# A change to a kernel

A Trainium2 kernel in Tile. Each change is traced through the code before it is run; then its result is given, and at the end why.

## The inputs

From the reference program:

~~~python
D_MODEL = 1024
BATCH = 1
SEQ = 256
DEPTH = 2
PLE_DIM = 256
N_MIXERS = 2
D_FF = 2816
FFN_HALF = 0.5
MLA_HEADS = 16
MLA_Q_RANK = 512
MLA_KV_RANK = 256
MLA_NOPE = 64
MLA_ROPE = 32
MLA_V = 64
ROPE_THETA = 10000.0
FOX_HEADS = 16
FOX_HEAD_DIM = 64
Q_BLOCK = 128
EPS = 1e-6
N_MLA_LAYERS = (DEPTH + N_MIXERS - 1) // N_MIXERS
N_FOX_LAYERS = DEPTH // N_MIXERS
kernel_name = "hybrid_mla_fox_macaron_ple"
_drawn_inputs = setup_inputs
def setup_inputs(seed: int = 0) -> dict:
    key = jax.random.key(seed)
    ks = iter(jax.random.split(key, 40))
    def dense(shape, fan_in):
        return jax.random.normal(next(ks), shape, jnp.float32) * (fan_in ** -0.5)
    def gain(shape):
        return 1.0 + 0.1 * jax.random.normal(next(ks), shape, jnp.float32)
    x = jax.random.normal(next(ks), (BATCH, SEQ, D_MODEL), jnp.float32)
    p = jax.random.normal(next(ks), (DEPTH, BATCH, SEQ, PLE_DIM), jnp.float32)
    positions = jnp.broadcast_to(jnp.arange(SEQ, dtype=jnp.int32), (BATCH, SEQ))
    na, nf = N_MLA_LAYERS, N_FOX_LAYERS
    fox_in = 3 * FOX_HEADS * FOX_HEAD_DIM + FOX_HEADS
    return {
        "x": x,
        "p": p,
        "positions": positions,
        "g_ffn1": gain((DEPTH, D_MODEL)),
        "g_mix": gain((DEPTH, D_MODEL)),
        "g_ffn2": gain((DEPTH, D_MODEL)),
        "g_ple": gain((DEPTH, D_MODEL)),
        "ffn1_w_in": dense((DEPTH, D_MODEL, 2 * D_FF), D_MODEL),
        "ffn1_w_out": dense((DEPTH, D_FF, D_MODEL), D_FF),
        "ffn2_w_in": dense((DEPTH, D_MODEL, 2 * D_FF), D_MODEL),
        "ffn2_w_out": dense((DEPTH, D_FF, D_MODEL), D_FF),
        "ple_w_proj": dense((DEPTH, PLE_DIM, D_MODEL), PLE_DIM),
        "ple_w_gate": dense((DEPTH, D_MODEL, D_MODEL), D_MODEL),
        "mla_w_in": dense((na, D_MODEL, MLA_Q_RANK + MLA_KV_RANK + MLA_ROPE), D_MODEL),
        "mla_g_q_lat": gain((na, MLA_Q_RANK)),
        "mla_w_uq": dense((na, MLA_Q_RANK, MLA_HEADS * (MLA_NOPE + MLA_ROPE)), MLA_Q_RANK),
        "mla_g_kv_lat": gain((na, MLA_KV_RANK)),
        "mla_w_ukv": dense((na, MLA_KV_RANK, MLA_HEADS * (MLA_NOPE + MLA_V)), MLA_KV_RANK),
        "mla_g_qn": gain((na, MLA_NOPE + MLA_ROPE)),
        "mla_g_kn": gain((na, MLA_NOPE + MLA_ROPE)),
        "mla_w_o": dense((na, MLA_HEADS * MLA_V, D_MODEL), MLA_HEADS * MLA_V),
        "fox_w_in": dense((nf, D_MODEL, fox_in), D_MODEL),
        "fox_b_f": jax.random.uniform(next(ks), (nf, FOX_HEADS), jnp.float32, 1.0, 4.0),
        "fox_g_qn": gain((nf, FOX_HEAD_DIM)),
        "fox_g_kn": gain((nf, FOX_HEAD_DIM)),
        "fox_w_o": dense((nf, FOX_HEADS * FOX_HEAD_DIM, D_MODEL), FOX_HEADS * FOX_HEAD_DIM),
    }
def setup_inputs(seed=0):
    import zlib
    import numpy as np
    out = dict(_drawn_inputs(seed))
    spreads = {}
    factors = {'mla_g_q_lat': 3.313,
     'mla_g_qn': 3.42,
     'mla_g_kn': 3.447,
     'fox_g_qn': 3.148,
     'fox_g_kn': 2.779}
    for name, (base, spread) in spreads.items():
        noise = np.random.default_rng([zlib.crc32(name.encode()), seed]).standard_normal(out[name].shape)
        drawn = base * np.exp(spread * noise) if base else spread * noise
        out[name] = __import__('jax').numpy.asarray(drawn.astype(out[name].dtype))
    for name, factor in factors.items():
        out[name] = (out[name] * factor).astype(out[name].dtype)
    return out
~~~

## The kernel

This version passes the check below. Parts that the changes do not touch are left out, as marked.

~~~python
import math
from contextlib import ExitStack
import concourse.bass as bass
import concourse.tile as tile
from concourse import mybir
from concourse._compat import with_exitstack
from concourse.masks import make_identity
F32 = mybir.dt.float32
F32R = mybir.dt.float32r
I32 = mybir.dt.int32
AF = mybir.ActivationFunctionType
ALU = mybir.AluOpType
AX = mybir.AxisListType
P = 128
S = 256
D = 1024
KD = D // P
FF = 2816
KF = FF // P
EPS = 1e-6
NEG = -1e30
HALF = 0.5
HEADS = 16
NOPE = 64
ROPE = 32
QK = NOPE + ROPE
VD = 64
QR = 512
KVR = 256
THETA = 10000.0
FIELDS = 2048
PIECE = 1024
class Weights:
    def __init__(self, nc, raw, split, ahead):
# ... lines 35 to 52 stand in the diff
            hi = self.split.tile([P, PIECE], F32R, name="whi", tag="whi")
# ... lines 54 to 61 stand in the diff
        while self.next_split <= min(u, len(self.units) - 1):
            while self.next_load <= min(self.next_split + 2, len(self.units) - 1):
                self._load(self.next_load)
                self.next_load += 1
            self._split(self.next_split)
            self.next_split += 1
    def get(self):
        u = self.next_use
        self.next_use += 1
        self.prefetch(u + self.ahead)
        pieces = self.tiles.pop(u)
        def block(k):
            for k0, n, h, low in pieces:
                if k0 <= k < k0 + n:
                    return h[:, k - k0, :], low[:, k - k0, :]
        return block
@with_exitstack
def trunk(ctx: ExitStack, tc: tile.TileContext, a: dict, out: bass.AP):
    nc = tc.nc
    PSUM = bass.MemoryType.PSUM
    const = ctx.enter_context(tc.tile_pool(name="const", bufs=1))
    act = ctx.enter_context(tc.tile_pool(name="act", bufs=2))
    stat = ctx.enter_context(tc.tile_pool(name="stat", bufs=2))
    raw = ctx.enter_context(tc.tile_pool(name="raw", bufs=3))
    split = ctx.enter_context(tc.tile_pool(name="split", bufs=6))
    psa = ctx.enter_context(tc.tile_pool(name="psa", bufs=2, space=PSUM))
    psb = ctx.enter_context(tc.tile_pool(name="psb", bufs=4, space=PSUM))
    def pa():
        return psa.tile([P, 1024], F32, name="pa", tag="pa")
    def pb():
        return psb.tile([P, 512], F32, name="pb", tag="pb")
    w = Weights(nc, raw, split, 2)
    def ffn_units(w_in, w_out):
# ... lines 95 to 108 stand in the diff
    FOX_V = 2 * HEADS * 64
    FOX_COLS = 3 * HEADS * 64 + HEADS
# ... lines 111 to 118 stand in the diff
            o_units(a["mla_w_o"][0])
# ... lines 120 to 136 stand in the diff
        nc.tensor.matmul(ps, lhsT=hi, rhs=x[:, k, 1, :], start=False, stop=False, skip_group_check=True)
        nc.tensor.matmul(ps, lhsT=lo, rhs=x[:, k, 0, :], start=False, stop=stop, skip_group_check=True)
    def mm_x(ps, wt, x, k, tt, start, stop):
        t = slice(tt * P, (tt + 1) * P)
# ... lines 141 to 156 stand in the diff
    grope = const.tile([P, 2, ROPE], F32, name="grope")
    nc.scalar.dma_start(grope[:, 0, :], a["mla_g_qn"][0, NOPE:].partition_broadcast(P))
    nc.scalar.dma_start(grope[:, 1, :], a["mla_g_kn"][0, NOPE:].partition_broadcast(P))
    bfb = const.tile([P, HEADS], F32, name="bfb")
    nc.scalar.dma_start(bfb, a["fox_b_f"][0].partition_broadcast(P))
    ident = const.tile([P, P], F32, name="ident")
    make_identity(nc, ident)
    mean_d = const.tile([P, P], F32, name="mean_d")
# ... lines 165 to 172 left out
    mask = const.tile([P, 2 * P], F32, name="mask")
    nc.gpsimd.memset(mask, 0.0)
    nc.gpsimd.affine_select(
        out=mask[:, P:], in_=mask[:, P:], compare_op=ALU.is_ge, fill=NEG, base=0, pattern=[[-1, P]], channel_multiplier=1
    )
# ... lines 178 to 197 stand in the diff
        t = stat.tile([P, n], F32, name=f"rs_t{n}", tag=f"rs_t{n}", bufs=1)
        xh = stat.tile([P, n], F32, name=f"rs_x{n}", tag=f"rs_x{n}", bufs=1)
        nc.vector.tensor_scalar(o.bitcast(I32), x.bitcast(I32), -0.5, 1597463007.0, op0=ALU.mult, op1=ALU.add)
        nc.vector.tensor_scalar(xh, x, -0.5, None, op0=ALU.mult)
        for _ in range(3):
            tt_op(t, o, o, ALU.mult)
            tt_op(t, t, xh, ALU.mult)
            nc.vector.scalar_tensor_tensor(o, t, 1.5, o, op0=ALU.add, op1=ALU.mult)
    h = const.tile([P, KD, S], F32, name="h")
    class Norm:
        def __init__(self, which, layer):
            self.which, self.layer = which, layer
            self.x = act.tile([P, KD, 2, S], F32R, name="xa", tag="xa")
            self.acc = None
        def chunk(self, dp):
            for c in (2 * dp, 2 * dp + 1):
                g = gain(self.which, self.layer, c)
                nc.scalar.activation(self.x[:, c, 0, :], h[:, c, :], AF.Copy, scale=g)
                nc.vector.scalar_tensor_tensor(
                    self.x[:, c, 1, :], h[:, c, :], g, self.x[:, c, 0, :].bitcast(F32), op0=ALU.mult, op1=ALU.subtract
                )
# ... lines 219 to 225 stand in the diff
            tt_op(ss, self.acc[:, 0, :], self.acc[:, 1, :], ALU.add)
            return ss
        def spread(self):
            ss = self.total()
            ms = pb()
            nc.tensor.matmul(ms[:, :S], lhsT=mean_d, rhs=ss, start=True, stop=True)
            x = stat.tile([P, S], F32, name="ms", tag="ms", bufs=1)
            nc.vector.tensor_scalar(x, ms[:, :S], EPS, None, op0=ALU.add)
            r = stat.tile([P, S], F32, name="r", tag="r")
            rsqrt(x, S, r)
            return r
        def by_token(self):
            ss = self.total()
            ms = pb()
            for tt in range(2):
                nc.tensor.matmul(
                    ms[:, tt : tt + 1], lhsT=ss[:, tt * P : (tt + 1) * P], rhs=mean_d[:, 0:1], start=True, stop=True
                )
            x = stat.tile([P, 2], F32, name="mst", tag="mst", bufs=1)
            nc.vector.tensor_scalar(x, ms[:, :2], EPS, None, op0=ALU.add)
            return x
    def two(r):
        return r.unsqueeze(1).broadcast_to([P, 2, S])
    def ffn(norm, after, fpool):
        x = norm.x
        hid = fpool.tile([P, KF, 2, S], F32R, name="hid", tag="hid", bufs=1)
# ... lines 252 to 270 stand in the diff
            hf = fpool.tile([P, 2, S], F32, name="hf", tag="hf")
# ... lines 272 to 293 stand in the diff
            sp = pb()
            nc.tensor.matmul(sp[:, :P], lhsT=qt[:dk, hd, :P], rhs=kt[:dk, hd, :P], start=True, stop=True)
            nc.tensor.matmul(sp[:, P : 3 * P], lhsT=qt[:dk, hd, P:], rhs=kt[:dk, hd, :], start=True, stop=True)
            sm = pool.tile([P, 3 * P], F32, name="sm", tag="sm", bufs=3)
            mx = pool.tile([P, 8], F32, name="mx", tag="mx", bufs=4)
            for tt, (c0, c1) in enumerate(((0, P), (P, 3 * P))):
# ... lines 300 to 308 left out
            for tt, (c0, c1) in enumerate(((0, P), (P, 3 * P))):
                sc = 1.0 if rq is None else rq[:, tt, hd : hd + 1]
# ... lines 311 to 316 left out
            tp = pb()
            for c in range(3):
                nc.tensor.transpose(tp[:, c * P : (c + 1) * P], sm[:, c * P : (c + 1) * P], ident)
            pt = pool.tile([P, 3 * P], F32, name="pt", tag="pt", bufs=4)
# ... lines 321 to 331 left out
        for n in range(2):
            nc.tensor.matmul(
                op[n * 64 : n * 64 + 64, P:S], lhsT=v[:, 1, 2 * j + n, :], rhs=pts[n][:, S:],
                start=False, stop=True, skip_group_check=True,
# ... lines 336 to 357 stand in the diff
        for hd in range(2):
            for tt in range(2):
                nc.tensor.transpose(tp[:dk, hd, tt * P : (tt + 1) * P], src[:, tt, hd, :], ident)
        if scale is None:
            nc.vector.tensor_copy(t[:dk], tp[:dk])
# ... lines 363 to 366 left out
    def rope_tables(pool):
# ... lines 368 to 373 left out
        for tt in range(2):
# ... lines 375 to 379 left out
        def parts(v):
            got = []
# ... lines 382 to 406 left out
        for x, pr, sg in ((a2, p2, 1.0), (a1, p1, 1.0), (kk, pc, -1.0)):
# ... lines 408 to 414 left out
        nc.scalar.activation(sn, hi, AF.Sin, scale=0.5)
# ... lines 416 to 422 left out
        for j in range(2):
            g1 = grope[:, j, :R2].unsqueeze(1).broadcast_to([P, 2, R2])
            g2 = grope[:, j, R2:].unsqueeze(1).broadcast_to([P, 2, R2])
            tt_op(rope_t[:, :, 2 * j, :R2], cs, g1, ALU.mult)
# ... lines 427 to 484 stand in the diff
        skv, rh = rs[:, :2], rs[:, 2:]
        nc.vector.scalar_tensor_tensor(s2, skv, 1.0 / QK, skv, op0=ALU.mult, op1=ALU.mult)
        nc.vector.scalar_tensor_tensor(pe2, rh, 1.0 / QK, rh, op0=ALU.mult, op1=ALU.mult)
# ... lines 488 to 494 stand in the diff
        tt_op(kr, kr, kb, ALU.add)
        tt_op(kr, kr, rh.unsqueeze(2).broadcast_to([P, 2, ROPE]), ALU.mult)
        v = pool.tile([P, 2, HEADS, VD], F32, name="v", tag="v", bufs=1)
# ... lines 498 to 504 stand in the diff
                for k in range(4):
                    mm_x(qp[:, tt, :384], wt(k), zt, k, tt, start=(k == 0), stop=(k == 3))
            wt = w.get()
            kvp = pa().rearrange("p (t c) -> p t c", t=2)
# ... lines 509 to 513 left out
            qn = pool.tile([P, 2, 4, QK], F32, name="qn", tag="qn")
            kn = pool.tile([P, 2, 4, QK], F32, name="kn", tag="kn")
            ms = pool.tile([P, 2, 2, 4], F32, name="msq", tag="msq")
            rk = pool.tile([P, 2, 2, 4], F32, name="rk", tag="rk")
            scr = pool.tile([P, 768], F32, name="scr", tag="scr", bufs=2)
# ... lines 519 to 524 left out
            scr = pool.tile([P, 768], F32, name="scr", tag="scr", bufs=2)
# ... lines 526 to 538 left out
            ks = pool.tile([P, 2, 4], F32, name="ks", tag="ks")
# ... lines 540 to 547 left out
            ra = pool.tile([P, 2, 4, ROPE], F32, name="ra", tag="ra", bufs=1)
            rb = pool.tile([P, 2, 4, ROPE], F32, name="rb", tag="rb", bufs=1)
            tc4 = rope_t[:, :, 0, :].unsqueeze(2).broadcast_to([P, 2, 4, ROPE])
            ts4 = rope_t[:, :, 1, :].unsqueeze(2).broadcast_to([P, 2, 4, ROPE])
            tt_op(ra, qn[:, :, :, NOPE:], tc4, ALU.mult)
# ... lines 553 to 564 stand in the diff
        AUG = HD + 2
        def group(n):
            ps = pa().rearrange("p (t c) -> p t c", t=2)
            for kh in range(2):
                wt = w.get()
                for tt in range(2):
                    for k in range(4):
                        mm_x(ps[:, tt, :n], wt(k), x, kh * 4 + k, tt, start=(kh + k == 0), stop=(kh == 1 and k == 3))
            return ps
        v = pool.tile([P, 2, HEADS, VD], F32, name="v", tag="v", bufs=1)
        o = act.tile([P, KD, 2, S], F32R, name="xa", tag="xa")
        vf = group(272)
        xt = norm.by_token()
        r = pool.tile([P, 2], F32, name="fr", tag="fr", bufs=1)
        rsqrt(xt, 2, r)
        ex = pool.tile([P, 2], F32, name="fex", tag="fex", bufs=1)
        nc.vector.tensor_scalar(ex, xt, EPS, None, op0=ALU.mult)
        def values(ps, h0, n):
            for tt in range(2):
                nc.scalar.activation(
                    v[:, tt, h0 : h0 + n, :], ps[:, tt, : n * VD].rearrange("p (h c) -> p h c", h=n), AF.Copy, scale=r[:, tt : tt + 1]
                )
        def tmp(name):
            return pool.tile([P, 2, HEADS], F32, name=name, tag=name, bufs=1)
        fl, t, s, q, m, cum, ncum = (tmp(f"f{j}") for j in range(7))
        for tt in range(2):
# ... lines 591 to 595 left out
        nc.scalar.activation(t, t, AF.Tanh, scale=0.5)
# ... lines 597 to 607 left out
        cp = pb()
        nc.tensor.matmul(cp[:, :HEADS], lhsT=upper, rhs=m[:, 0, :], start=True, stop=True)
        nc.tensor.matmul(cp[:, HEADS : 2 * HEADS], lhsT=ones, rhs=m[:, 0, :], start=True, stop=False)
        nc.tensor.matmul(cp[:, HEADS : 2 * HEADS], lhsT=upper, rhs=m[:, 1, :], start=False, stop=True)
# ... lines 612 to 653 stand in the diff
            nc.scalar.dma_start(pn[:, tt, :], a["p"][i, 0, tt * P : (tt + 1) * P, :])
        pt = act.tile([P, 2, 2, S], F32R, name="pt_in", tag="pt_in", bufs=1)
        tp = pb().rearrange("p (k t) -> p k t", k=2)
        for k in range(2):
            for tt in range(2):
                nc.tensor.transpose(tp[:, k, tt * P : (tt + 1) * P], pn[:, tt, k * P : (k + 1) * P], ident)
# ... lines 660 to 662 left out
    def ple(norm, pt, after, pool):
        x = norm.x
        wt = w.get()
        pr = []
        for q in range(2):
            ps = pa().rearrange("p (b t) -> p b t", b=4)
            for b in range(4):
                for k in range(2):
                    c = (4 * q + b) * P
                    mm_w(ps[:, b, :], wt(k), slice(c, c + P), pt, k, start=(b % 2 == 0 and k == 0), stop=(k == 1))
            pr.append(ps)
        r = None
        for dp in range(4):
            wt = w.get()
            gp = pb().rearrange("p (b t) -> p b t", b=2)
            for kh in range(2):
                for b in range(2):
                    for k in range(kh * 4, kh * 4 + 4):
                        mm_w(gp[:, b, :], wt(k), slice(b * P, (b + 1) * P), x, k, start=(k == 0 and b == 0), stop=(k == KD - 1))
            if r is None:
                r = norm.spread()
            gt = pool.tile([P, 2, S], F32, name="gt", tag="gt")
            tt_op(gt, gp, two(r), ALU.mult)
            nc.scalar.activation(gt, gt, AF.Sigmoid)
# ... lines 687 to 701 stand in the diff
        for c in range(2):
            for tt in range(2):
                nc.tensor.transpose(
                    tp[:, c, tt * P : (tt + 1) * P], xn[:, tt, (2 * dp + c) * P : (2 * dp + c + 1) * P], ident
# ... lines 706 to 711 stand in the diff
            ffn(norm, nxt, pool)
            if i == 0:
                rope_tables(pool)
        norm = nxt
        with tc.tile_pool(name=f"mix_{i}", bufs=2, reuse_waits="tile") as pool:
            lazy = Lazy(Norm, 2, i)
            (mla if i == 0 else fox)(norm, lazy, pool)
            norm = lazy.norm
        pt = p_parts(i)
        nxt = Norm(3, i)
# ... lines 722 to 730 stand in the diff
    def chunk(self, dp):
        if self.norm is None:
            n, which, layer = self.make
            self.norm = n(which, layer)
        self.norm.chunk(dp)
# ... lines 736 to 759 left out
~~~

## The check

Each version is built for the chip and then run in the instruction-level simulator with its race detector on. The run must end, and the outputs must be finite and agree with the reference within bounds. A version can fail by a data race, a semaphore race, a deadlock, NaN or inf, wrong values, a read of memory that it has not written, or a refusal by the build. The simulator fills memory that was never written with NaN and refuses most reads of bytes that still belong to an earlier tile. Tile gives a tile its slot at its first write; tiles of one tag take their slots in the order in which the code first writes them, while other ready work may be reordered; a deadlock over slots is found when the kernel is built. The race detector takes semaphore waits and drains, with what follows from them, as order. Queue order serves between TensorE's matmuls and transposes, except in the row-tile case below; on another engine it does not order a compute instruction's write after an earlier compute instruction's read, whatever the distance. It also counts as data races, when nothing orders them, two engines on one PSUM bank and 32-partition quadrant, reads included; two matmuls from different row tiles of one tiling mode into one bank and quadrant; and two Pool instructions in which different Q7 cores both read or both write the same 16 partitions, the cores being counted from each operand's start partition. A wait on an engine's compute instruction covers its earlier compute instructions. Most reads of SBUF or PSUM bytes last written under another tensor's name are refused, padding included.

## Change 1, to the kernel above

~~~diff
--- before.py
+++ after.py
@@ -35,18 +35,25 @@
         self.nc, self.raw, self.split, self.ahead = nc, raw, split, ahead
         self.units, self.tiles, self.next_load, self.next_split, self.next_use = [], {}, 0, 0, 0
         self.loaded = {}
-    def add(self, src, piece_axis=None):
+    def add(self, *src):
         self.units.append(src)
     def _load(self, u):
-        src = self.units[u]
-        k, c = src.shape[0] // P, src.shape[1]
+        k, c = self.units[u][0].shape[0] // P, sum(src.shape[1] for src in self.units[u])
         raw = self.raw.tile([P, FIELDS], F32, name="raw", tag="raw")
         view = raw[:, : k * c].rearrange("p (k c) -> p k c", k=k)
-        self.nc.sync.dma_start(view, src.rearrange("(k p) c -> p k c", p=P))
+        step = k if u else 2
+        for k0 in range(0, k, step):
+            c0 = 0
+            for src in self.units[u]:
+                c1 = c0 + src.shape[1]
+                rows = src[k0 * P : (k0 + step) * P, :]
+                self.nc.sync.dma_start(view[:, k0 : k0 + step, c0:c1], rows.rearrange("(k p) c -> p k c", p=P))
+                c0 = c1
         self.loaded[u] = (view, k, c)
     def _split(self, u):
         view, k, c = self.loaded.pop(u)
         per = max(1, PIECE // c) if k * c > PIECE else k
+        step = per if u else 2
         pieces = []
         for k0 in range(0, k, per):
             n = min(per, k - k0)
@@ -54,8 +61,11 @@
             lo = self.split.tile([P, PIECE], F32R, name="wlo", tag="wlo")
             h = hi[:, : n * c].rearrange("p (k c) -> p k c", k=n)
             low = lo[:, : n * c].rearrange("p (k c) -> p k c", k=n)
-            self.nc.scalar.copy(h, view[:, k0 : k0 + n, :])
-            self.nc.vector.tensor_tensor(low, view[:, k0 : k0 + n, :], h.bitcast(F32), op=ALU.subtract)
+            for j in range(0, n, step):
+                part = slice(j, min(j + step, n))
+                whole = view[:, k0 + part.start : k0 + part.stop, :]
+                self.nc.scalar.copy(h[:, part, :], whole)
+                self.nc.vector.tensor_tensor(low[:, part, :], whole, h[:, part, :].bitcast(F32), op=ALU.subtract)
             pieces.append((k0, n, h, low))
         self.tiles[u] = pieces
     def prefetch(self, u):
@@ -95,14 +105,14 @@
         for f in range(KF // 2):
             w.add(w_in[:, f * 256 : (f + 1) * 256])
             w.add(w_in[:, FF + f * 256 : FF + (f + 1) * 256])
+        for dp in range(4):
+            for k0 in range(0, KF, 8):
+                w.add(w_out[k0 * P : min(k0 + 8, KF) * P, dp * 256 : (dp + 1) * 256])
+    def o_units(w_o):
         for half in range(2):
-            for k0 in range(0, KF, 4):
-                n = min(4, KF - k0)
-                w.add(w_out[k0 * P : (k0 + n) * P, half * 512 : (half + 1) * 512])
-    def o_units(w_o):
-        for kh in range(2):
-            for half in range(2):
-                w.add(w_o[kh * 512 : (kh + 1) * 512, half * 512 : (half + 1) * 512])
+            w.add(w_o[:512, half * 512 : (half + 1) * 512])
+        for k in (4, 6):
+            w.add(w_o[k * P : (k + 2) * P, :])
     def halves(m, c0, c1):
         for kh in range(2):
             w.add(m[kh * 512 : (kh + 1) * 512, c0:c1])
@@ -111,8 +121,10 @@
     for i in range(2):
         ffn_units(a["ffn1_w_in"][i], a["ffn1_w_out"][i])
         if i == 0:
-            halves(a["mla_w_in"][0], 0, QR)
-            halves(a["mla_w_in"][0], QR, QR + KVR + ROPE)
+            mw = a["mla_w_in"][0]
+            for c in range(3):
+                w.add(mw[:, c * 256 : (c + 1) * 256])
+            w.add(mw[:, QR + KVR :], mw[:, : P - ROPE])
             for g in range(4):
                 w.add(a["mla_w_uq"][0][:, g * 384 : (g + 1) * 384])
                 w.add(a["mla_w_ukv"][0][:, g * 512 : (g + 1) * 512])
@@ -120,17 +132,22 @@
         else:
             fw = a["fox_w_in"][0]
             halves(fw, FOX_V + 768, FOX_COLS)
-            for g in range(2):
-                halves(fw, g * 512, (g + 1) * 512)
-                halves(fw, 1024 + g * 512, 1024 + (g + 1) * 512)
-                if g == 0:
-                    halves(fw, FOX_V, FOX_V + 384)
-                    halves(fw, FOX_V + 384, FOX_V + 768)
+            for g in range(4):
+                w.add(fw[:, g * 256 : (g + 1) * 256])
+                w.add(fw[:, 1024 + g * 256 : 1024 + (g + 1) * 256])
+                if g < 2:
+                    halves(fw, FOX_V + g * 384, FOX_V + (g + 1) * 384)
             o_units(a["fox_w_o"][0])
         ffn_units(a["ffn2_w_in"][i], a["ffn2_w_out"][i])
         w.add(a["ple_w_proj"][i])
-        for g in range(4):
-            w.add(a["ple_w_gate"][i][:, g * 256 : (g + 1) * 256])
+        pg = a["ple_w_gate"][i]
+        if i == 0:
+            for g in range(4):
+                w.add(pg[:, g * 256 : (g + 1) * 256])
+        else:
+            for kh in range(2):
+                for half in range(2):
+                    w.add(pg[kh * 512 : (kh + 1) * 512, half * 512 : (half + 1) * 512])
     def mm_w(ps, wt, cols, x, k, start, stop):
         hi, lo = wt[0][:, cols], wt[1][:, cols]
         nc.tensor.matmul(ps, lhsT=hi, rhs=x[:, k, 0, :], start=start, stop=False, skip_group_check=True)
@@ -141,16 +158,21 @@
         nc.tensor.matmul(ps, lhsT=x[:, k, 0, t], rhs=wt[0], start=start, stop=False, skip_group_check=True)
         nc.tensor.matmul(ps, lhsT=x[:, k, 0, t], rhs=wt[1], start=False, stop=False, skip_group_check=True)
         nc.tensor.matmul(ps, lhsT=x[:, k, 1, t], rhs=wt[0], start=False, stop=stop, skip_group_check=True)
+    grow1 = const.tile([16, P], F32, name="grow1")
+    nc.scalar.dma_start(grow1, a["g_ffn1"].rearrange("l (k p) -> (l k) p", p=P))
     xn = raw.tile([P, FIELDS], F32, name="raw", tag="raw").rearrange("p (t d) -> p t d", t=2)
-    for tt in range(2):
-        nc.scalar.dma_start(xn[:, tt, :], a["x"][0, tt * P : (tt + 1) * P, :])
-    grow = const.tile([68, P], F32, name="grow")
+    for dp in range(4):
+        c = slice(dp * 256, (dp + 1) * 256)
+        nc.scalar.dma_start(xn[:, :, c], a["x"][0, :, c].rearrange("(t p) c -> p t c", p=P))
+    w.prefetch(0)
+    grow = const.tile([58, P], F32, name="grow")
     nc.vector.memset(grow, 0.0)
-    for t, name in enumerate(("g_ffn1", "g_mix", "g_ffn2", "g_ple")):
+    for t, name in enumerate(("g_mix", "g_ffn2", "g_ple")):
         nc.scalar.dma_start(grow[t * 16 : (t + 1) * 16, :], a[name].rearrange("l (k p) -> (l k) p", p=P))
     for t, name in enumerate(("mla_g_qn", "mla_g_kn", "fox_g_qn", "fox_g_kn")):
-        nc.scalar.dma_start(grow[64 + t : 65 + t, : a[name].shape[1]], a[name])
-    w.prefetch(0)
+        nc.scalar.dma_start(grow[48 + t : 49 + t, : a[name].shape[1]], a[name])
+    nc.scalar.dma_start(grow[52:56, :], a["mla_g_q_lat"].rearrange("l (k p) -> (l k) p", p=P))
+    nc.scalar.dma_start(grow[56:58, :], a["mla_g_kv_lat"].rearrange("l (k p) -> (l k) p", p=P))
     pos_i = const.tile([P, 2], I32, name="pos_i")
     for tt in range(2):
         nc.scalar.dma_start(pos_i[:, tt : tt + 1], a["positions"][0, tt * P : (tt + 1) * P].unsqueeze(1))
@@ -178,20 +200,15 @@
     invf = const.tile([P, ROPE // 2], F32, name="invf")
     for j in range(ROPE // 2):
         nc.gpsimd.memset(invf[:, j : j + 1], float(THETA ** (-2.0 * j / ROPE)))
-    gvec = const.tile([P, 68], F32, name="gvec")
-    gps = pb()
-    nc.tensor.transpose(gps[:, :68], grow, ident[:68, :68])
-    nc.vector.tensor_copy(gvec, gps[:, :68])
+    gvec = const.tile([P, 74], F32, name="gvec")
+    def gains(rows, n, c):
+        gps = pb()
+        nc.tensor.transpose(gps[:, :n], rows, ident[:n, :n])
+        nc.vector.tensor_copy(gvec[:, c : c + n], gps[:, :n])
+    gains(grow1, 16, 0)
     def gain(which, layer, k):
         j = which * 16 + layer * 8 + k
         return gvec[:, j : j + 1]
-    qsc = const.tile([P, 2], F32, name="qsc")
-    nc.vector.memset(qsc[:, 0:1], QK**-0.5)
-    nc.vector.memset(qsc[:, 1:2], 1.0)
-    for j, (c, sc) in enumerate(((64, QK**-0.5), (66, VD**-0.5))):
-        nc.vector.scalar_tensor_tensor(
-            qsc[:NOPE, j : j + 1], gvec[:NOPE, c : c + 1], sc, gvec[:NOPE, c + 1 : c + 2], op0=ALU.mult, op1=ALU.mult
-        )
     def tt_op(o, x, y, op):
         nc.vector.tensor_tensor(o, x, y, op=op)
     def rsqrt(x, n, o):
@@ -219,7 +236,7 @@
             sq = stat.tile([P, 2, S], F32, name="sq", tag="sq")
             nc.scalar.activation(sq, h[:, 2 * dp : 2 * dp + 2, :], AF.Square)
             if self.acc is not None:
-                tt_op(sq, sq, self.acc, ALU.add)
+                nc.gpsimd.tensor_tensor(sq, sq, self.acc, op=ALU.add)
             self.acc = sq
         def total(self):
             ss = stat.tile([P, S], F32, name="ss", tag="ss", bufs=1)
@@ -252,19 +269,24 @@
         r = rh = None
         for f in range(KF // 2):
             ps = pa().rearrange("p (u b t) -> p u b t", u=2, b=2)
-            for u in range(2):
-                wt = w.get()
-                for kh in range(2):
+            def part(u, wt, ks):
+                for k in ks:
                     for b in range(2):
-                        for k in range(kh * 4, kh * 4 + 4):
-                            mm_w(
-                                ps[:, u, b, :], wt(k), slice(b * P, (b + 1) * P), x, k,
-                                start=(k == 0 and b == 0), stop=(k == KD - 1),
-                            )
-                if r is None:
-                    r = norm.spread()
-                    rh = stat.tile([P, S], F32, name="rh", tag="rh")
-                    nc.vector.tensor_scalar(rh, r, HALF, None, op0=ALU.mult)
+                        mm_w(
+                            ps[:, u, b, :], wt(k), slice(b * P, (b + 1) * P), x, k,
+                            start=(k == 0 and b == 0), stop=(k == KD - 1),
+                        )
+            if f == 0:
+                wg, wu = w.get(), w.get()
+                for ks in (range(6), range(6, KD)):
+                    part(0, wg, ks)
+                    part(1, wu, ks)
+                r = norm.spread()
+                rh = stat.tile([P, S], F32, name="rh", tag="rh")
+                nc.vector.tensor_scalar(rh, r, HALF, None, op0=ALU.mult)
+            else:
+                for u in range(2):
+                    part(u, w.get(), range(KD))
             gt = fpool.tile([P, 2, S], F32, name="gt", tag="gt")
             tt_op(gt, ps[:, 0], two(r), ALU.mult)
             nc.scalar.activation(gt, gt, AF.Silu)
@@ -272,22 +294,21 @@
             tt_op(hf, gt, ps[:, 1], ALU.mult)
             nc.scalar.copy(hid[:, 2 * f : 2 * f + 2, 0, :], hf)
             tt_op(hid[:, 2 * f : 2 * f + 2, 1, :], hf, hid[:, 2 * f : 2 * f + 2, 0, :].bitcast(F32), ALU.subtract)
-        for half in range(2):
-            ps = pa().rearrange("p (b t) -> p b t", b=4)
-            for k0 in range(0, KF, 4):
+        for dp in range(4):
+            ps = pb().rearrange("p (b t) -> p b t", b=2)
+            for k0 in range(0, KF, 8):
                 wt = w.get()
-                for k in range(min(4, KF - k0)):
-                    for b in range(4):
+                for k in range(min(8, KF - k0)):
+                    for b in range(2):
                         mm_w(
                             ps[:, b, :], wt(k), slice(b * P, (b + 1) * P), hid, k0 + k,
-                            start=(k0 + k == 0 and b % 2 == 0), stop=(k0 + k == KF - 1),
+                            start=(k0 + k == 0 and b == 0), stop=(k0 + k == KF - 1),
                         )
-            for dp in range(2):
-                ot = fpool.tile([P, 2, S], F32, name="ot", tag="ot")
-                tt_op(ot, ps[:, 2 * dp : 2 * dp + 2, :], two(rh), ALU.mult)
-                c = slice(half * 4 + 2 * dp, half * 4 + 2 * dp + 2)
-                tt_op(h[:, c, :], h[:, c, :], ot, ALU.add)
-                after.chunk(half * 2 + dp)
+            ot = fpool.tile([P, 2, S], F32, name="ot", tag="ot")
+            tt_op(ot, ps, two(rh), ALU.mult)
+            c = slice(2 * dp, 2 * dp + 2)
+            tt_op(h[:, c, :], h[:, c, :], ot, ALU.add)
+            after.chunk(dp)
     def attend(pool, qt, kt, dk, v, rq, o, j):
         pts = []
         for hd in range(2):
@@ -336,22 +357,34 @@
             )
         nc.scalar.copy(o[:, j, 0, :], op[:, :S])
         tt_op(o[:, j, 1, :], op[:, :S], o[:, j, 0, :].bitcast(F32), ALU.subtract)
-    def out_proj(o, after):
-        ps = [pa().rearrange("p (b t) -> p b t", b=4) for _ in range(2)]
-        for kh in range(2):
+    class OutProj:
+        def __init__(self, o, after):
+            self.o, self.after = o, after
+            self.ps = [pa().rearrange("p (b t) -> p b t", b=4) for _ in range(2)]
+        def mm(self, wt, k, j, cols):
+            mm_w(
+                self.ps[j // 4][:, j % 4, :], wt, slice(cols, cols + P), self.o, k, start=(k == 0 and j % 2 == 0), stop=(k == KD - 1)
+            )
+        def first(self):
             for half in range(2):
                 wt = w.get()
                 for k in range(4):
                     for b in range(4):
-                        mm_w(
-                            ps[half][:, b, :], wt(k), slice(b * P, (b + 1) * P), o, kh * 4 + k,
-                            start=(kh == 0 and k == 0 and b % 2 == 0), stop=(kh == 1 and k == 3),
-                        )
-                if kh == 1:
-                    for dp in range(2):
-                        c = slice(half * 4 + 2 * dp, half * 4 + 2 * dp + 2)
-                        tt_op(h[:, c, :], h[:, c, :], ps[half][:, 2 * dp : 2 * dp + 2, :], ALU.add)
-                        after.chunk(half * 2 + dp)
+                        self.mm(wt(k), k, half * 4 + b, b * P)
+        def rest(self):
+            wt = w.get()
+            for k in range(2):
+                for j in range(KD):
+                    self.mm(wt(k), 4 + k, j, j * P)
+            wt = w.get()
+            for dp in range(4):
+                for k in range(2):
+                    for j in (2 * dp, 2 * dp + 1):
+                        self.mm(wt(k), 6 + k, j, j * P)
+                c = slice(2 * dp, 2 * dp + 2)
+                b = 2 * (dp % 2)
+                tt_op(h[:, c, :], h[:, c, :], self.ps[dp // 2][:, b : b + 2, :], ALU.add)
+                self.after.chunk(dp)
     def heads_t(pool, src, dk, name, scale):
         t = pool.tile([P, 2, S], F32, name=name, tag=name)
         tp = pb().rearrange("p (h t) -> p h t", h=2)
@@ -427,58 +460,76 @@
             tt_op(rope_t[:, :, 2 * j, R2:], cs, g2, ALU.mult)
             nc.vector.scalar_tensor_tensor(rope_t[:, :, 2 * j + 1, :R2], sn, -1.0, g2, op0=ALU.mult, op1=ALU.mult)
             tt_op(rope_t[:, :, 2 * j + 1, R2:], sn, g1, ALU.mult)
+    def mixed(dense, attn, o, after):
+        got = {0: dense(0)}
+        for g in range(4):
+            if g < 3:
+                got[g + 1] = dense(g + 1)
+            else:
+                proj = OutProj(o, after)
+                proj.first()
+            attn(g, *got.pop(g))
+        proj.rest()
     def mla(norm, after, pool):
         x = norm.x
         R2 = ROPE // 2
-        glat = pool.tile([P, QR + KVR], F32, name="glat", tag="glat", bufs=1)
-        nc.gpsimd.dma_start(glat[:, :QR], a["mla_g_q_lat"][0].partition_broadcast(P))
-        nc.gpsimd.dma_start(glat[:, QR:], a["mla_g_kv_lat"][0].partition_broadcast(P))
-        za = pa().rearrange("p (t c) -> p t c", t=2)
-        zb = pa().rearrange("p (t c) -> p t c", t=2)
-        for ps, n in ((za, QR), (zb, KVR + ROPE)):
-            for kh in range(2):
-                wt = w.get()
-                for tt in range(2):
-                    for k in range(4):
-                        mm_x(ps[:, tt, :n], wt(k), x, kh * 4 + k, tt, start=(kh + k == 0), stop=(kh == 1 and k == 3))
+        zps = [pa().rearrange("p (b t) -> p b t", b=4) for _ in range(2)]
+        zt = pool.tile([P, 6, 2, S], F32R, name="zt", tag="zt", bufs=1)
+        kpet = pool.tile([ROPE, S], F32, name="kpet", tag="kpet", bufs=1)
+        def zmm(c, wt, ks):
+            for k in ks:
+                for b in range(2 if c < 3 else 1):
+                    mm_w(
+                        zps[c // 2][:, 2 * (c % 2) + b, :], wt(k), slice(b * P, (b + 1) * P), x, k,
+                        start=(k == 0 and b == 0), stop=(k == KD - 1),
+                    )
+        wa, wb = w.get(), w.get()
+        for ks in (range(6), range(6, KD)):
+            zmm(0, wa, ks)
+            zmm(1, wb, ks)
+        zmm(2, w.get(), range(KD))
+        zmm(3, w.get(), range(KD))
+        sq = []
+        for c in range(3):
+            zc = zps[c // 2][:, 2 * (c % 2) : 2 * (c % 2) + 2, :]
+            for b in range(2):
+                g = gvec[:, 68 + 2 * c + b : 69 + 2 * c + b]
+                nc.scalar.activation(zt[:, 2 * c + b, 0, :], zc[:, b, :], AF.Copy, scale=g)
+                nc.vector.scalar_tensor_tensor(
+                    zt[:, 2 * c + b, 1, :], zc[:, b, :], g, zt[:, 2 * c + b, 0, :].bitcast(F32), op0=ALU.mult, op1=ALU.subtract
+                )
+            zq = pool.tile([P, 2, S], F32, name="zq", tag="zq", bufs=3)
+            nc.scalar.activation(zq, zc, AF.Square)
+            sq.append(zq)
+        nc.scalar.copy(kpet, zps[1][:ROPE, 2, :])
+        nc.gpsimd.tensor_tensor(sq[0], sq[0], sq[1], op=ALU.add)
+        for zq in (sq[0], sq[2]):
+            nc.gpsimd.tensor_tensor(zq[:, 0, :], zq[:, 0, :], zq[:, 1, :], op=ALU.add)
         xt = norm.by_token()
-        zg = pool.tile([P, 2, QR + KVR], F32, name="zg", tag="zg", bufs=1)
+        sp = pb()
+        for j, zq in enumerate((sq[0], sq[2])):
+            for tt in range(2):
+                nc.tensor.matmul(
+                    sp[:, 2 * j + tt : 2 * j + tt + 1], lhsT=zq[:, 0, tt * P : (tt + 1) * P], rhs=mean_d[:, :1], start=True, stop=True
+                )
+        for tt in range(2):
+            nc.tensor.transpose(
+                sp[:, 64 + tt * ROPE : 64 + (tt + 1) * ROPE], kpet[:, tt * P : (tt + 1) * P], ident[:ROPE, :ROPE]
+            )
+        sums = pool.tile([P, 3, 2], F32, name="sums", tag="sums", bufs=1)
+        nc.vector.tensor_copy(sums[:, :2, :], sp[:, :4].rearrange("p (j t) -> p j t", j=2))
         kpe = pool.tile([P, 2, ROPE], F32, name="kpe", tag="kpe", bufs=1)
-        sums = pool.tile([P, 3, 2], F32, name="sums", tag="sums", bufs=1)
-        zt = pool.tile([P, 6, 2, S], F32R, name="zt", tag="zt", bufs=1)
-        for tt in range(2):
-            tt_op(zg[:, tt, :QR], za[:, tt, :], glat[:, :QR], ALU.mult)
-            scr = pool.tile([P, 768], F32, name="scr", tag="scr", bufs=2)
-            nc.scalar.activation(scr[:, :QR], za[:, tt, :], AF.Square, accum_out=sums[:, 0, tt : tt + 1])
-            tp = pb()
-            for c in range(4):
-                nc.tensor.transpose(tp[:, c * P : (c + 1) * P], zg[:, tt, c * P : (c + 1) * P], ident)
-            tpv = tp.rearrange("p (c t) -> p c t", c=4)
-            t = slice(tt * P, (tt + 1) * P)
-            nc.scalar.copy(zt[:, :4, 0, t], tpv)
-            tt_op(zt[:, :4, 1, t], tpv, zt[:, :4, 0, t].bitcast(F32), ALU.subtract)
-        for tt in range(2):
-            tt_op(zg[:, tt, QR:], zb[:, tt, :KVR], glat[:, QR:], ALU.mult)
-            scr = pool.tile([P, 768], F32, name="scr", tag="scr", bufs=2)
-            nc.scalar.activation(scr[:, :KVR], zb[:, tt, :KVR], AF.Square, accum_out=sums[:, 1, tt : tt + 1])
-            nc.scalar.activation(
-                scr[:, KVR : KVR + ROPE], zb[:, tt, KVR : KVR + ROPE], AF.Square, accum_out=sums[:, 2, tt : tt + 1]
-            )
-            nc.vector.tensor_copy(kpe[:, tt, :], zb[:, tt, KVR : KVR + ROPE])
-            tp = pb()
-            for c in range(2):
-                nc.tensor.transpose(tp[:, c * P : (c + 1) * P], zg[:, tt, QR + c * P : QR + (c + 1) * P], ident)
-            tpv = tp.rearrange("p (c t) -> p c t", c=4)[:, :2]
-            t = slice(tt * P, (tt + 1) * P)
-            nc.scalar.copy(zt[:, 4:, 0, t], tpv)
-            tt_op(zt[:, 4:, 1, t], tpv, zt[:, 4:, 0, t].bitcast(F32), ALU.subtract)
+        nc.vector.tensor_copy(kpe, sp[:, 64 : 64 + 2 * ROPE].rearrange("p (t c) -> p t c", t=2))
+        kb = pool.tile([P, 2, ROPE], F32, name="kb", tag="kb", bufs=1)
+        tt_op(kb, kpe, kpe, ALU.mult)
+        nc.vector.tensor_reduce(sums[:, 2, :], kb, axis=AX.X, op=ALU.add)
         small = pool.tile([P, 16], F32, name="small", tag="small", bufs=1)
         ex, yq, yk, rr, e2, pe2, s2 = (small[:, 2 * j : 2 * j + 2] for j in range(7))
         nc.vector.tensor_scalar(ex, xt, EPS, None, op0=ALU.mult)
-        nc.vector.scalar_tensor_tensor(yq, sums[:, 0, :], 1.0 / QR, ex, op0=ALU.mult, op1=ALU.add)
+        nc.vector.scalar_tensor_tensor(yq, sums[:, 0, :], D / QR, ex, op0=ALU.mult, op1=ALU.add)
         nc.vector.tensor_scalar(yq, yq, EPS, None, op0=ALU.mult)
         yr = pool.tile([P, 4], F32, name="yr", tag="yr", bufs=1)
-        nc.vector.scalar_tensor_tensor(yr[:, :2], sums[:, 1, :], 1.0 / KVR, ex, op0=ALU.mult, op1=ALU.add)
+        nc.vector.scalar_tensor_tensor(yr[:, :2], sums[:, 1, :], D / KVR, ex, op0=ALU.mult, op1=ALU.add)
         nc.vector.tensor_copy(yr[:, 2:], xt)
         rs = pool.tile([P, 4], F32, name="rs", tag="rs", bufs=1)
         rsqrt(yr, 4, rs)
@@ -488,7 +539,6 @@
         tt_op(pe2, pe2, sums[:, 2, :], ALU.mult)
         nc.vector.tensor_scalar(pe2, pe2, EPS, None, op0=ALU.add)
         kr = pool.tile([P, 2, ROPE], F32, name="kr", tag="kr", bufs=1)
-        kb = pool.tile([P, 2, ROPE], F32, name="kb", tag="kb", bufs=1)
         tt_op(kr, kpe, rope_t[:, :, 2, :], ALU.mult)
         tt_op(kb[:, :, :R2], kpe[:, :, R2:], rope_t[:, :, 3, :R2], ALU.mult)
         tt_op(kb[:, :, R2:], kpe[:, :, :R2], rope_t[:, :, 3, R2:], ALU.mult)
@@ -498,7 +548,7 @@
         o = act.tile([P, KD, 2, S], F32R, name="xa", tag="xa")
         def by_head(t):
             return t.unsqueeze(2).broadcast_to([P, 2, 4])
-        for g in range(4):
+        def dense(g):
             wt = w.get()
             qp = pa().rearrange("p (t c) -> p t c", t=2)
             for tt in range(2):
@@ -553,12 +603,14 @@
             tt_op(rb[:, :, :, :R2], qn[:, :, :, NOPE + R2 :], ts4[:, :, :, :R2], ALU.mult)
             tt_op(rb[:, :, :, R2:], qn[:, :, :, NOPE : NOPE + R2], ts4[:, :, :, R2:], ALU.mult)
             tt_op(qn[:, :, :, NOPE:], ra, rb, ALU.add)
+            return qn, kn, rk
+        def attn(g, qn, kn, rk):
             for j in range(2):
                 hs = slice(2 * j, 2 * j + 2)
                 qt = heads_t(pool, qn[:, :, hs, :], QK, "qt", qsc[:QK, 0:1])
                 kt = heads_t(pool, kn[:, :, hs, :], QK, "kt", None)
                 attend(pool, qt, kt, QK, v, rk[:, 0, :, hs], o, 2 * g + j)
-        out_proj(o, after)
+        mixed(dense, attn, o, after)
     def fox(norm, after, pool):
         x = norm.x
         HD = 64
@@ -612,42 +664,48 @@
         cpv = cp[:, : 2 * HEADS].rearrange("p (t h) -> p t h", t=2)
         nc.vector.tensor_copy(cum, cpv)
         nc.vector.tensor_scalar(ncum, cpv, -1.0, None, op0=ALU.mult)
-        def normed(ps, g, name, extra):
-            scr = pool.tile([P, 1024], F32, name="scr", tag="scr", bufs=2)
-            nc.scalar.activation(scr.rearrange("p (t c) -> p t c", t=2), ps, AF.Square)
-            ms = pool.tile([P, 2, 8], F32, name="fms", tag="fms")
-            rk = pool.tile([P, 2, 8], F32, name="frk", tag="frk")
-            nc.vector.tensor_reduce(
-                ms.rearrange("p t h -> p (t h)"), scr.rearrange("p (h c) -> p h c", c=HD), axis=AX.X, op=ALU.add
-            )
-            nc.vector.scalar_tensor_tensor(
-                ms, ms, 1.0 / HD, ex.unsqueeze(2).broadcast_to([P, 2, 8]), op0=ALU.mult, op1=ALU.add
-            )
-            rsqrt(ms.rearrange("p t h -> p (t h)"), 16, rk.rearrange("p t h -> p (t h)"))
-            t8 = pool.tile([P, 2, 8, AUG], F32, name=name, tag=name)
-            tt_op(
-                t8[:, :, :, :HD], ps.rearrange("p t (h c) -> p t h c", h=8),
-                rk.unsqueeze(3).broadcast_to([P, 2, 8, HD]), ALU.mult,
-            )
-            for c, src in enumerate(extra):
-                dst = t8[:, :, :, HD + c]
-                if src is None:
-                    nc.gpsimd.memset(dst, 1.0)
-                else:
-                    nc.vector.tensor_copy(dst, src[:, :, 8 * g : 8 * g + 8])
-            return t8
-        for g in range(2):
-            qa = normed(group(512), g, "qa", (cum, None))
-            ka = normed(group(512), g, "ka", (None, ncum))
-            if g == 0:
-                values(group(384), 0, 6)
-                values(group(384), 6, 6)
-            for j in range(4):
+        def dense(g):
+            ps = pa().rearrange("p (u t c) -> p u t c", u=2, t=2)
+            for u in range(2):
+                wt = w.get()
+                for k in range(KD):
+                    for tt in range(2):
+                        mm_x(ps[:, u, tt, :], wt(k), x, k, tt, start=(k == 0 and tt == 0), stop=(k == KD - 1))
+            ms = pool.tile([P, 2, 2, 4], F32, name="fms", tag="fms")
+            rk = pool.tile([P, 2, 2, 4], F32, name="frk", tag="frk")
+            for u in range(2):
+                scr = pool.tile([P, 512], F32, name="scr", tag="scr", bufs=2)
+                nc.scalar.activation(scr.rearrange("p (t c) -> p t c", t=2), ps[:, u], AF.Square)
+                nc.vector.tensor_reduce(
+                    ms[:, u].rearrange("p t h -> p (t h)"), scr.rearrange("p (h c) -> p h c", c=HD), axis=AX.X, op=ALU.add
+                )
+            exb = ex.unsqueeze(1).unsqueeze(3).broadcast_to([P, 2, 2, 4])
+            nc.vector.scalar_tensor_tensor(ms, ms, 1.0 / HD, exb, op0=ALU.mult, op1=ALU.add)
+            rsqrt(ms.rearrange("p u t h -> p (u t h)"), 16, rk.rearrange("p u t h -> p (u t h)"))
+            got = []
+            for u, extra in enumerate(((cum, None), (None, ncum))):
+                t4 = pool.tile([P, 2, 4, AUG], F32, name="qk"[u] + "a", tag="qk"[u] + "a")
+                tt_op(
+                    t4[:, :, :, :HD], ps[:, u].rearrange("p t (h c) -> p t h c", h=4),
+                    rk[:, u].unsqueeze(3).broadcast_to([P, 2, 4, HD]), ALU.mult,
+                )
+                for c, src in enumerate(extra):
+                    dst = t4[:, :, :, HD + c]
+                    if src is None:
+                        nc.gpsimd.memset(dst, 1.0)
+                    else:
+                        nc.gpsimd.tensor_copy(dst, src[:, :, 4 * g : 4 * g + 4])
+                got.append(t4)
+            if g < 2:
+                values(group(384), 6 * g, 6)
+            return got
+        def attn(g, qa, ka):
+            for j in range(2):
                 hs = slice(2 * j, 2 * j + 2)
                 qt = heads_t(pool, qa[:, :, hs, :], AUG, "qt", qsc[:AUG, 1:2])
                 kt = heads_t(pool, ka[:, :, hs, :], AUG, "kt", None)
-                attend(pool, qt, kt, AUG, v, None, o, 4 * g + j)
-        out_proj(o, after)
+                attend(pool, qt, kt, AUG, v, None, o, 2 * g + j)
+        mixed(dense, attn, o, after)
     def p_parts(i):
         pn = act.tile([P, 2, 256], F32, name="on", tag="on")
         for tt in range(2):
@@ -687,15 +745,47 @@
             tt_op(gt, gt, pr[dp // 2][:, 2 * (dp % 2) : 2 * (dp % 2) + 2, :], ALU.mult)
             tt_op(h[:, 2 * dp : 2 * dp + 2, :], h[:, 2 * dp : 2 * dp + 2, :], gt, ALU.add)
             after.chunk(dp)
-    class Result:
-        def chunk(self, dp):
-            tp = pb().rearrange("p (t c) -> p t c", t=2)
-            for tt in range(2):
-                for c in range(2):
-                    nc.tensor.transpose(tp[:, tt, c * P : (c + 1) * P], h[:, 2 * dp + c, tt * P : (tt + 1) * P], ident)
-            on = act.tile([P, 2, 256], F32, name="on", tag="on")
-            nc.vector.tensor_copy(on, tp)
-            nc.sync.dma_start(out[0].rearrange("(t p) d -> p t d", p=P)[:, :, dp * 256 : (dp + 1) * 256], on)
+    def ple_last(norm, pt, pool):
+        x = norm.x
+        wt = w.get()
+        pr = pool.tile([P, 2, D], F32, name="pr", tag="pr", bufs=1)
+        hn = pool.tile([P, 2, D], F32, name="hn", tag="hn", bufs=1)
+        for half in range(2):
+            c = slice(half * 512, (half + 1) * 512)
+            for tt in range(2):
+                ps = pb()
+                for k in range(2):
+                    mm_x(ps, (wt(k)[0][:, c], wt(k)[1][:, c]), pt, k, tt, start=(k == 0), stop=(k == 1))
+                nc.scalar.copy(pr[:, tt, c], ps)
+        gp = [pa().rearrange("p (t c) -> p t c", t=2) for _ in range(2)]
+        for kh in range(2):
+            for half in range(2):
+                wt = w.get()
+                c = slice(half * 512, (half + 1) * 512)
+                for tt in range(2):
+                    for k in range(4):
+                        mm_x(gp[half][:, tt, :], wt(k), x, kh * 4 + k, tt, start=(kh + k == 0), stop=(kh == 1 and k == 3))
+                if kh == 0:
+                    continue
+                if half == 0:
+                    xt = norm.by_token()
+                    r = pool.tile([P, 2], F32, name="pr_r", tag="pr_r", bufs=1)
+                    rsqrt(xt, 2, r)
+                    for q in range(2):
+                        for tt in range(2):
+                            tp = pb()
+                            for b in range(4):
+                                nc.tensor.transpose(tp[:, b * P : (b + 1) * P], h[:, 4 * q + b, tt * P : (tt + 1) * P], ident)
+                            nc.vector.tensor_copy(hn[:, tt, q * 512 : (q + 1) * 512], tp)
+                for tt in range(2):
+                    for q in range(2):
+                        cq = slice(q * 256, (q + 1) * 256)
+                        co = slice(half * 512 + q * 256, half * 512 + q * 256 + 256)
+                        gt = pool.tile([P, 256], F32, name="gn", tag="gn", bufs=4)
+                        nc.scalar.activation(gt, gp[half][:, tt, cq], AF.Sigmoid, scale=r[:, tt : tt + 1])
+                        tt_op(gt, gt, pr[:, tt, co], ALU.mult)
+                        tt_op(gt, gt, hn[:, tt, co], ALU.add)
+                        nc.sync.dma_start(out[0, tt * P : (tt + 1) * P, co], gt)
     norm = Norm(0, 0)
     for dp in range(4):
         tp = pb().rearrange("p (c t) -> p c t", c=2)
@@ -706,6 +796,14 @@
                 )
         nc.vector.tensor_copy(h[:, 2 * dp : 2 * dp + 2, :], tp)
         norm.chunk(dp)
+    gains(grow, 58, 16)
+    qsc = const.tile([P, 2], F32, name="qsc")
+    nc.vector.memset(qsc[:, 0:1], QK**-0.5)
+    nc.vector.memset(qsc[:, 1:2], 1.0)
+    for j, (c, sc) in enumerate(((64, QK**-0.5), (66, VD**-0.5))):
+        nc.vector.scalar_tensor_tensor(
+            qsc[:NOPE, j : j + 1], gvec[:NOPE, c : c + 1], sc, gvec[:NOPE, c + 1 : c + 2], op0=ALU.mult, op1=ALU.mult
+        )
     for i in range(2):
         nxt = Norm(1, i)
         with tc.tile_pool(name=f"ffn1_{i}", bufs=2, reuse_waits="tile") as pool:
@@ -722,9 +820,12 @@
         with tc.tile_pool(name=f"ffn2_{i}", bufs=2, reuse_waits="tile") as pool:
             ffn(norm, nxt, pool)
             norm = nxt
-            lazy = Lazy(Norm, 0, 1) if i == 0 else Result()
-            ple(norm, pt, lazy, pool)
-            norm = lazy.norm if i == 0 else None
+            if i == 0:
+                lazy = Lazy(Norm, 0, 1)
+                ple(norm, pt, lazy, pool)
+                norm = lazy.norm
+            else:
+                ple_last(norm, pt, pool)
 class Lazy:
     def __init__(self, norm, which, layer):
         self.make, self.norm = (norm, which, layer), None
~~~

### Trace

1. Diff in order.
- `Weights.add/_load/_split`: several sources per unit; unit 0 loaded and split in steps of 2; tags raw, whi, wlo.
- Unit lists: w_out in 4 column strips of up to 8 k-blocks; o_units 2+2; mla_w_in as 3×256 plus 32+96 columns; fox in 4 groups; ple_w_gate in quarters for layer 1.
- Preamble: grow1 [16,P], grow [58,P], gvec [P,74]; xn in 4 DMAs; prefetch(0) moved; gains() twice; qsc moved.
- Norm: accumulation on GpSimd.
- ffn: first trip takes two units; the down projection uses pb.
- OutProj replaces out_proj; mixed() interleaves dense and attn.
- `mla`: transposed latents in zps, new zq, kpet, sp. fox: dense/attn with t4.
- `ple_last` replaces Result: tags pr, hn, gn, pr_r in the ffn2 pool.

2. Do units fit their tiles? raw has 2048 fields. w_out: k=8, c=256 gives 2048; last strip k=6 gives 1536. w_o: 4×512 and 2×1024. mla chunk: 8×256. The two-source unit: 8×(32+96)=1024. Pieces: c=1024 gives per=1, c=512 per=2, c=256 per=4, c=128 per=8, each 1024 fields at most. For unit 0, per=4 and step=2 give parts 0:2 and 2:4. All fit.

3. Does get order match add order? mla: three chunks, the 128-column unit, then uq/ukv per g through dense(0..3), then `first()` with two `w_o[:512, ...]` units, then k=4 and k=6 in `rest()`. fox: halves 272, then q, k and, for g<2, two value halves, as `dense` consumes them. ffn: `for dp ... for k0 in range(0, KF, 8)` on both sides. ple layer 1: kh outer, half inner on both sides. The lists agree.

4. Can the double `w.get(), w.get()` starve slots? The second get at u+1 splits through u+3: eight hi tiles against `bufs=6`. The pieces of u+3 wait for those of u, whose matmuls `part(0, wg, ks)` read only u, u+1 and x. Other ready work may pass the blocked copy, so those matmuls run and release u. No cycle; mla's wa, wb behave the same way.

5. Initial raw slots: xn and units 0, 1, 2 make four tiles in 3 slots. Unit 2 waits; unit 0 is released by its own split, which needs only load 0. No cycle.

6. PSUM accumulation. zps: `2 * (c % 2) + b` with 256 columns puts each c in its own bank; start at k=0, b=0 clears the bank, and b=1 then finds clear bits and overwrites. Down projection: one pb bank, same form. OutProj: j%2==0 starts each bank at k=0. fox dense: ps[:, u] is one bank, and its start is at k=0, tt=0 only. In ple_last each tt of gp is a full bank with its own start. The sums survive, because each of these banks gets a single start, on its first matmul; the Trainium skill's PSUM page says a start clears bits over the bank and leaves the data.

7. pa slots: at g=3 the projection holds both pa tiles across attn(3). heads_t and attend's sp and tp use pb; the allocation of op stands in left-out lines, so that one point is undecided here. `first()` reads o chunks 0–3, written by attn(0) and attn(1). `rest()` reads 4–7 after attn(3).

8. Gain columns: grow rows 0–47 land at 16–63, 48–51 at 64–67, 52–55 at 68–71, 56–57 at 72–73. `68 + 2 * c + b` runs 68..73, and qsc reads 64..67. The second gains() call precedes every such read. Partial rows are zeroed by `memset(grow, 0.0)`.

9. mla statistics: mean_d's fill is in left-out lines. by_token uses it as the mean over D, so `D / QR` restores the mean over 512. sums row 2 is a raw sum, as pe2 expects. sp columns 0–3 and 64–127 are written before they are read. kpet is [32, S], transposed with ident[:32,:32]. GpSimd operands in zq, Norm and t4 are SBUF. Each is legal.

10. tags across mixed(): two generations of qn/kn/rk (or qa/ka) live with bufs=2; dense(g+2) comes after attn(g). xa: the next Norm's first write follows the last read of x. This order closes.

11. Space in ffn2_1. `ple(norm, pt, lazy, pool)` added little, since its projection stayed in PSUM and its gt shared a tag. `ple_last(norm, pt, pool)` gets the pool that holds hid. Different tags do not share slots. Bytes per partition:
- hid 22·2·256·4 = 45056, bufs=1.
- gt, hf, ot: 2048·2 each = 12288.
- pr 2·1024·4 = 8192; hn 8192; gn 1024·4 bufs = 4096; pr_r small.
- Pool: 77824 plus pr_r.

12. Open at the same time:
- act: xa 16384·2 = 32768, on 2048·2 = 4096, pt_in 4096; 40960.
- raw 8192·3 = 24576.
- split, two tags, 4096·6 each: 49152.
- stat: r 2048, rh 2048, sq 4096, ss 1024, ms 1024, rs_t256 1024, rs_x256 1024 = 12288, plus small tiles.
- const: h 8192.
Running sum: 77824+40960=118784; +24576=143360; +49152=192512; +12288=204800; +8192=212992.

13. The Trainium skill's SBUF page gives 224 KiB active less 16 KiB descriptor scratch, about 208 KiB, which is 212992 bytes. The sum already equals it with most of const uncounted: grope 256, bfb 64, ident 512, mean_d 512, mask 1024, gvec 296, grow and grow1 1024, invf 64, so at least 3752 more. With rope_t and the upper and ones matrices the total is near 219000.

14. Does the earlier kernel contradict this limit? Its ffn2 pool was 57344, well under. Its mla pool was the peak: glat 3072, zg 6144, zt 12288, scr 6144, v 8192, qn+kn 12288, ra+rb 2048, sm 4608, pt 6144, qt+kt 8192 is 69120, plus about 1400 of small tiles. With a base of about 141000 that is near 211500, just below 212992. The limit is consistent with that passing version, and the new pool is some 7300 bytes larger than that peak.

15. Could anything shrink the sum? The new mla pool drops glat and zg, but it closes before ffn2_1 opens. hid is dead when pr is written, yet it has its own tag in the same open pool. Removing Result does not remove tag on, which p_parts writes. No printed line returns the space.

16. Weighing: order, accumulation and values close on the printed lines, apart from the unseen op allocation. The certain problem is the last ffn2 pool, whose pr, hn and gn push SBUF above the usable size. This would be met at build time, before any run. The forecast is a refusal for lack of space; the residual doubt is whether the builder's limit really is 208 KiB.

Verdict before the run: the build refuses it (chance of passing: 27 in 100).

### Result

The version was refused by the build.

~~~text
AssertionError: scalar_tensor_tensor: in1 lowers to [[2, 128], [0, 2], [1, 2], [0, 4]], which has 3 free dimensions of more than one element; the compiler back end takes at most two besides the partition dimension (contiguous dimensions merge: slice or rearrange the operand so that they do, or issue one scalar_tensor_tensor per outer index) (the compiler back end: "ScalarTensorTensor instruction requires 2D or 3D inputs")
  line 816, in trunk: (mla if i == 0 else fox)(norm, lazy, pool)
  line 708, in fox: mixed(dense, attn, o, after)
  line 464, in mixed: got = {0: dense(0)}
  line 683, in dense: nc.vector.scalar_tensor_tensor(ms, ms, 1.0 / HD, exb, op0=ALU.mult, op1=ALU.add)
~~~

## Trying a fix

The message says that `in1` of a `scalar_tensor_tensor` lowers to `[[2, 128], [0, 2], [1, 2], [0, 4]]`: three free dimensions of more than one element, where two are allowed. Its place is `dense` of `fox`. There `exb = ex.unsqueeze(1).unsqueeze(3).broadcast_to([P, 2, 2, 4])` repeats the [P, 2] tile `ex` over u with step 0, walks t with step 1 and repeats over the heads with step 0; no neighbouring pair merges. The old `normed` passed only t and 8 heads. The single call over both units set the fault off. A repair must give each call an operand with t and heads alone, so one call per u, as the message proposes; this needs no new tile. The other printed new `scalar_tensor_tensor` calls have at most two free dimensions.

~~~diff
--- before.py
+++ after.py
@@ -680,6 +680,7 @@
                     ms[:, u].rearrange("p t h -> p (t h)"), scr.rearrange("p (h c) -> p h c", c=HD), axis=AX.X, op=ALU.add
                 )
-            exb = ex.unsqueeze(1).unsqueeze(3).broadcast_to([P, 2, 2, 4])
-            nc.vector.scalar_tensor_tensor(ms, ms, 1.0 / HD, exb, op0=ALU.mult, op1=ALU.add)
+            exb = ex.unsqueeze(2).broadcast_to([P, 2, 4])
+            for u in range(2):
+                nc.vector.scalar_tensor_tensor(ms[:, u], ms[:, u], 1.0 / HD, exb, op0=ALU.mult, op1=ALU.add)
             rsqrt(ms.rearrange("p u t h -> p (u t h)"), 16, rk.rearrange("p u t h -> p (u t h)"))
             got = []
~~~

Each call now sees `exb` as [0 or 1 step over] t and 4 heads, two free dimensions, and writes its own half of `ms` before `rsqrt` reads all 16 values, so the arithmetic is unchanged. The refusal came before `ffn2_1` was opened, and it may have hidden a shortage there: the printed tiles of that pool and of the open ones come to about 218600 bytes per partition against about 208 KiB usable. That weighs more than any risk in the patch. Chance of passing: 32 in 100.

The patched version was refused by the build.

~~~text
ValueError: Not enough space for pool "ffn2_1" with 76.03125 kb per partition, max_allocated=0 in MemoryType.SB. There was 69.8125 kb per partition left
  Pool allocated at kernel.py:821
  line 859, in kernel: trunk(tc, args, out)
~~~

### A second try, on top of the first

The first fault is gone: the trace passed `dense` of `fox` and reached the fault it hid, which steps 11 to 13 of the trace found. The message gives pool `ffn2_1` 76.03125 kb per partition, with 69.8125 kb left. That is 77856 bytes against 71488, so 6368 are missing. The pool holds hid 45056, gt, hf and ot 12288, pr 8192, hn 8192, gn 4096 and the padded pr_r 32. The call `ple_last(norm, pt, pool)` adds the last four, 20512 bytes, to a pool whose hid is read for the last time by the down projection of `ffn`. A repair must let them use those dead bytes. Closing `ffn2_1` first and opening an own pool for `ple_last` does so without changing a tile; `norm.x` and `pt` lie in `act` and stay alive.

~~~diff
--- before.py
+++ after.py
@@ -826,5 +826,6 @@
                 ple(norm, pt, lazy, pool)
                 norm = lazy.norm
-            else:
+        if i == 1:
+            with tc.tile_pool(name="ple_1", bufs=2, reuse_waits="tile") as pool:
                 ple_last(norm, pt, pool)
 class Lazy:
~~~

`ffn2_1` falls to 57344 bytes and `ple_1` takes 20512, each under the 71488 left, so the space closes. The first copies into pr now wait for the uses of the tiles whose bytes they take; those uses come earlier in the code and need nothing from `ple_last`, so no cycle arises. Both pr and hn are written whole before they are read. What remains is that this build stopped before scheduling, so slot order and values are still untested. Chance of passing: 77 in 100.

The patched version passed the check.

The run confirms both patches together for the check; the patched version was not run on a chip. They cure both faults and keep the change. In the first try, "A repair must give each call an operand with t and heads alone" is too strict: any operand with at most two free dimensions after merging meets the rule, and the message also offers to slice or rearrange. There `exb` has step 1 over t and step 0 over the heads. Also in the first try, "the printed tiles" as counted in steps 11 to 13, without the small ones, give 216744; 218600 guessed at left-out lines. "A repair must let them use those dead bytes" is false: 6368 were missing, and an `xa` slot of 16384 is free too. "Stopped before scheduling" is not in the message.

## Why change 1 failed

The rule that decides the first refusal comes from the message: `scalar_tensor_tensor` takes at most two free dimensions of more than one element besides the partition dimension, after contiguous neighbours merge. `ms` is contiguous and merges into one, so only the view `exb` broke the rule. The earlier `normed` made the same sum per tensor with `ex.unsqueeze(2).broadcast_to([P, 2, 8])`, two free dimensions, which protected it.

The second refusal goes by the rule of steps 11 to 13: pools open together must fit the usable bytes of a partition, and without `offset=` tiles of different tags in one open pool never share them. Before the change, `Result` took its tile from `act` under tag `on` and `ple` kept its projection in PSUM, so the last ffn2 pool held little beyond hid and the ffn tiles.

On a chip. The build refuses this version, so no program exists and nothing reaches a chip.

The trace in hindsight. The first refusal was forecast by a wrong cause: no step tested the shape of `exb`. The space fault was real but stood behind it.

Step 16 is false where it forecasts "a refusal for lack of space" as what this build would meet: the build stopped first at the operand in fox's `dense`. Its words on order, accumulation and values say nothing of operand shapes.

Steps 11 to 13 recount correctly: pool 77824 plus pr_r, running sum 212992, printed const extras 3752. The total near 219000 guesses `rope_t` and two matrices from left-out lines. The second refusal agrees with it: if the limit is 212992, the 71488 left mean 141504 for the other pools, and with the pool of 77856 that makes 219360. The message does not print the limit itself, but the printed tiles of the other pools as counted in steps 12 and 13, 138920 bytes, and the 71488 left already make 210408, so the limit is at least that.

The pass of the patched version leaves no deadlock for step 7's unseen op allocation in the unchanged interleaving.

To carry over. For each operand of a new or changed `scalar_tensor_tensor`, above all where two calls are fused by broadcasting over a new axis, write the steps and counts, merge contiguous neighbours, and check that at most two free dimensions of more than one element are left. A space total over the limit stays a fault of its own, even when another refusal comes first.
